# A change to a kernel

A Trainium2 kernel in raw Bass. Each change is traced through the code before it is run; then its result is given, and at the end why.

## The inputs

From the reference program:

~~~python
D_MODEL = 1024
BATCH = 1
SEQ = 512
DEPTH = 1
HEAD_DIM = 64
MIX_WIDTH = D_MODEL
RWKV_WIDTH = MIX_WIDTH // 2
FOX_WIDTH = MIX_WIDTH - RWKV_WIDTH
RWKV_HEADS = RWKV_WIDTH // HEAD_DIM
FOX_HEADS = FOX_WIDTH // HEAD_DIM
DECAY_LORA = 64
AAA_LORA = 64
GATE_LORA = 128
RWKV_IN = 3 * RWKV_WIDTH + DECAY_LORA + AAA_LORA + GATE_LORA
FOX_IN = 3 * FOX_WIDTH + FOX_HEADS
IN_WIDTH = RWKV_IN + FOX_IN
RWKV_SPLITS = [RWKV_WIDTH, 2 * RWKV_WIDTH, 3 * RWKV_WIDTH,
               3 * RWKV_WIDTH + DECAY_LORA, 3 * RWKV_WIDTH + DECAY_LORA + AAA_LORA]
FOX_SPLITS = [FOX_WIDTH, 2 * FOX_WIDTH, 3 * FOX_WIDTH]
Q_BLOCK = 128
N_EXPERTS = 32
TOP_K = 4
D_FF = D_MODEL
MOE_BLOCK = 128
SWIGLU_ALPHA = 1.702
SWIGLU_LIMIT = 7.0
RMS_EPS = 1e-5
RWKV_GN_EPS = 64e-5
kernel_name = "hymba_rwkv7_fox_moe_layer"
_drawn_inputs = setup_inputs
def setup_inputs(seed: int = 0) -> dict:
    key = jax.random.key(seed)
    ks = jax.random.split(key, 25)
    L = DEPTH
    f32 = jnp.float32
    def nrm(k, shape, scale):
        return scale * jax.random.normal(k, shape, f32)
    return {
        "x": jax.random.normal(ks[0], (BATCH, SEQ, D_MODEL), f32),
        "attn_norm_g": 1.0 + nrm(ks[1], (L, D_MODEL), 0.02),
        "w_in": nrm(ks[2], (L, D_MODEL, IN_WIDTH), D_MODEL ** -0.5),
        "rwkv_mu": jax.random.uniform(ks[3], (L, RWKV_IN), f32),
        "rwkv_w0": jax.random.uniform(ks[4], (L, RWKV_WIDTH), f32, -6.0, -0.5),
        "rwkv_w_up": nrm(ks[5], (L, DECAY_LORA, RWKV_WIDTH), 0.5 * DECAY_LORA ** -0.5),
        "rwkv_a0": nrm(ks[6], (L, RWKV_WIDTH), 0.5),
        "rwkv_a_up": nrm(ks[7], (L, AAA_LORA, RWKV_WIDTH), AAA_LORA ** -0.5),
        "rwkv_g_up": nrm(ks[8], (L, GATE_LORA, RWKV_WIDTH), GATE_LORA ** -0.5),
        "rwkv_k_k": 0.85 + nrm(ks[9], (L, RWKV_WIDTH), 0.02),
        "rwkv_k_a": 1.0 + nrm(ks[10], (L, RWKV_WIDTH), 0.02),
        "rwkv_r_k": nrm(ks[11], (L, RWKV_HEADS, HEAD_DIM), 0.1),
        "rwkv_ln_w": 1.0 + nrm(ks[12], (L, RWKV_WIDTH), 0.02),
        "rwkv_ln_b": nrm(ks[13], (L, RWKV_WIDTH), 0.01),
        "fox_f_bias": jax.random.uniform(ks[14], (L, FOX_HEADS), f32, 1.0, 4.0),
        "fox_out_g": 1.0 + nrm(ks[15], (L, FOX_WIDTH), 0.02),
        "w_out": nrm(ks[16], (L, MIX_WIDTH, D_MODEL), MIX_WIDTH ** -0.5),
        "ffn_norm_g": 1.0 + nrm(ks[17], (L, D_MODEL), 0.02),
        "router_w": nrm(ks[18], (L, D_MODEL, N_EXPERTS), D_MODEL ** -0.5),
        "router_b": nrm(ks[19], (L, N_EXPERTS), 0.01),
        "expert_w1": nrm(ks[20], (L, N_EXPERTS, D_MODEL, 2 * D_FF), D_MODEL ** -0.5),
        "expert_b1": nrm(ks[21], (L, N_EXPERTS, 2 * D_FF), 0.01),
        "expert_w2": nrm(ks[22], (L, N_EXPERTS, D_FF, D_MODEL), D_FF ** -0.5),
        "expert_b2": nrm(ks[23], (L, N_EXPERTS, D_MODEL), 0.01),
        "final_norm_g": 1.0 + nrm(ks[24], (D_MODEL,), 0.02),
    }
def setup_inputs(seed=0):
    import zlib
    import numpy as np
    out = dict(_drawn_inputs(seed))
    spreads = {}
    factors = {'rwkv_w_up': 2.772,
     'rwkv_k_k': 3.683,
     'rwkv_ln_w': 3.328,
     'rwkv_ln_b': 6.506,
     'expert_b1': 8.0,
     'expert_b2': 8.0,
     'final_norm_g': 2.852}
    for name, (base, spread) in spreads.items():
        noise = np.random.default_rng([zlib.crc32(name.encode()), seed]).standard_normal(out[name].shape)
        drawn = base * np.exp(spread * noise) if base else spread * noise
        out[name] = __import__('jax').numpy.asarray(drawn.astype(out[name].dtype))
    for name, factor in factors.items():
        out[name] = (out[name] * factor).astype(out[name].dtype)
    return out
~~~

## The kernel

This version passes the check below. Parts that the changes do not touch are left out, as marked.

~~~python
import concourse.bass as bass
from concourse import mybir
from contextlib import ExitStack
import math
def hymba_layer(nc, x, attn_norm_g, w_in, mu, w0, w_up, a0, a_up, g_up, k_k, k_a, r_k, ln_w, ln_b,
                f_bias, out_g, w_out, ffn_norm_g, router_w, router_b, w1, b1, w2, b2, final_norm_g, out):
    f32 = mybir.dt.float32
    f32r = mybir.dt.float32r
    bf16 = mybir.dt.bfloat16
    i32 = mybir.dt.int32
    u32 = mybir.dt.uint32
    ALU = mybir.AluOpType
    ACT = mybir.ActivationFunctionType
    AX = mybir.AxisListType.X
    P = 128
    T, D = x.shape[1], x.shape[2]
    TT, KT = T // P, D // P
    H, N = r_k.shape[1], r_k.shape[2]
    HW = H * N
    JT = HW // P
# ... lines 21 to 46 left out
    LOW = 4
    DB = 1 << LOW
# ... lines 49 to 57 left out
    with ctx:
        end_of = {}
        def sb(name, shape, dt=f32):
# ... lines 61 to 65 left out
        def sem(name):
            return ctx.enter_context(nc.semaphore(name))
        slots = sb("slots", [P, CH, KT, CW])
        xs = sb("xs", [P, TT, D])
        hT = sb("hT", [P, KT, T])
# ... lines 71 to 99 left out
        fo = region(slot_flat[0], 4 * T, TT * HW).rearrange("p (b c) -> p b c", b=TT)
# ... lines 101 to 117 left out
        KAR = per_chunk(*(region(m, 0, H * 2 * C).rearrange("p (h t) -> p h t", h=H) for m in (qkf, CTf)))
        BR = per_chunk(*(region(m, o, H * C).rearrange("p (h t) -> p h t", h=H) for m, o in ((qkf, 2 * H * C), (Lf, 0))))
        MV = per_chunk(region(qkf, 3 * H * C + HW, HW), region(Lf, H * C + HW, HW))
# ... lines 121 to 124 left out
        U = per_chunk(region(fv2, TT * HW + 2 * HW, HW), region(XTf, HW, HW))
# ... lines 126 to 178 left out
        def vec(nm, j=None):
            a, n = VR[nm]
            return vecT[:, a:a + n] if j is None else vecT[:, a + j:a + j + 1]
# ... lines 182 to 191 left out
        OFF = (TT - 1) * P
# ... lines 193 to 195 left out
        DW = 2 * DB * DB
        dblock = stepm[:, 0:DW].rearrange("p (f r c) -> p f r c", f=2, c=DB)
        dprod = stepm[:, OFF + 2 * P:OFF + 4 * P].rearrange("p (f x) -> p f x", f=2)
        dinv = levmask[:, 0:LOW, :].rearrange("p l c -> p (l c)").rearrange("p (f r c) -> p f r c", f=2, c=DB)
# ... lines 200 to 261 left out
        banks = ctx.enter_context(nc.psum_tensor("banks", [P, 8, 512], f32))
        bank = [banks[:, b, :] for b in range(8)]
# ... lines 264 to 305 left out
        diag_written = [sem(f"diag_written{f}") for f in range(2)]
        diag_read = [sem(f"diag_read{f}") for f in range(2)]
# ... lines 308 to 314 stand in the diff
        state_ready = sem("state_ready")
        gn_rstd_ready = sem("gn_rstd_ready")
# ... lines 317 to 381 left out
        def put(name, b):
            plan[name] = (b, uses[b])
            uses[b] += 1
        U_ORDER = [12, 13, 14, 15, 0, 1, 2, 3, 4, 5, 6, 7, 8, 9, 10, 11, 16, 17, 18, 19, 20, 21, 22, 23, 24, 25]
        L_BEHIND = [19, 21, 23, 24]
        for tt in range(TT):
            for half in range(2):
                put(("hT", tt, half), 2 * tt + half)
        put(("vec",), 0)
        nrot = 0
        def rot(name):
            nonlocal nrot
            put(name, nrot % 8)
            nrot += 1
        for m in U_ORDER:
# ... lines 397 to 412 left out
            if m in L_BEHIND:
                for g in range(2):
                    rot(("L", L_BEHIND.index(m), g))
# ... lines 416 to 423 stand in the diff
            for lv in range(LOW, LEVELS):
                st += [("P", tt, lv, hf) for tt in pair for hf in range(2)]
                st += [("XT", tt, lv, hf) for tt in pair for hf in range(2)]
                if lv < LEVELS - 1:
                    st += [("X", tt, lv, hf) for tt in pair for hf in range(2)]
            return st
        def by_halves(pair):
            return [st for f in range(2) for st in inversion(pair) if st[-1] == f]
        def prepare(tt):
            tokens = [("vt", tt), ("bt", tt), ("kt", tt)]
            masked = [("KAR", tt, g, jj) for jj in range(2) for g in range(2)] + [("BR", tt, g) for g in range(2)]
            return [("kt", tt)] if tt == 0 else tokens + masked
        def between(a, b):
            st, taken = [], 0
            for n, stage in enumerate(a):
                st.append(stage)
                while taken * len(a) < (n + 1) * len(b) and taken < len(b):
                    st.append(b[taken])
                    taken += 1
                if stage[0] == "fox":
                    st.append(("foxT", stage[1]))
            return st
        fox_stages = [("fox", i) for i in range(FOX_STEPS)]
        rwkv_stages = [("KAR", 0, g, 0) for g in range(2)] + [("fvT", JT - 1), ("fox", 0)] + [("KAR", 0, g, 1) for g in range(2)] + [("foxT", 0)] \
# ... lines 448 to 457 stand in the diff
                        ("pos", 0), ("o", 2, 0), ("h2T", 1, 0), ("h2T", 1, 1), ("o", 2, 1), ("lg", 1),
                        ("h2T", 2, 0), ("h2T", 2, 1), ("pos", 1), ("o", 3, 0), ("lg", 2), ("h2T", 3, 0),
                        ("pos", 2), ("o", 3, 1), ("x0", 0), ("h2T", 3, 1), ("lg", 3), ("x0", 1), ("x0", 2),
                        ("pos", 3), ("x0", 3)]
# ... lines 462 to 467 left out
        for st in rwkv_stages:
            kind, tt = st[0], st[1]
            if kind == "fox":
                if tt < len(units):
                    put(("S", *units[tt]), tt % 2)
# ... lines 473 to 480 stand in the diff
            elif kind in ("X0", "P", "X", "XT"):
                put(st, 2 * (tt % 2) + nth_of[tt % 2] % 2)
# ... lines 483 to 488 stand in the diff
                put(st, 6)
# ... lines 490 to 496 stand in the diff
            b, n = plan[name]
            eng.wait_ge(bank_full[b], n + 1)
# ... lines 499 to 520 left out
        def _(sp):
            sp.dma_start(xs[:, 0, :], x[0, 0:P, :]).then_inc(x_in[0], 16)
            sp.dma_start(g1row, attn_norm_g.to_broadcast([P, D])).then_inc(g1_in, 16)
# ... lines 524 to 531 left out
            sp.dma_start(wff[:, :, :], w_in[0, :, w_in.shape[2] - H:].rearrange("(k p) f -> p k f", p=P)).then_inc(ff_in, 16)
            at = 0
            for src in (attn_norm_g, mu, w0, a0, k_k, k_a, None, out_g, ffn_norm_g):
                v = r_k[0].rearrange("h n -> (h n)") if src is None else src[0]
                n = v.shape[0] // P
                sp.dma_start(vec_rows[at:at + n, :], v.rearrange("(j p) -> j p", p=P)).then_inc(vec_in, 16)
                at += n
# ... lines 539 to 541 left out
            sp.dma_start(lnw[:, :], ln_w.to_broadcast([P, HW])).then_inc(small_in, 16)
            sp.dma_start(lnb[:, :], ln_b.to_broadcast([P, HW])).then_inc(small_in, 16)
            sp.dma_start(rw[:, :, :], router_w[0].rearrange("(k p) e -> p k e", p=P)).then_inc(small_in, 16)
            sp.dma_start(rb[:, :], router_b.to_broadcast([P, E])).then_inc(small_in, 16)
# ... lines 546 to 549 left out
            def write_blocks(j):
                sp.wait_ge(scm_ready, j + 1)
                for k in range(ND):
                    at = slice(k * DB, (k + 1) * DB)
                    sp.dma_start(diag_in[j, k].rearrange("m r c -> r m c"), L_all[at, j, :, at]).then_inc(diag_written[j // 2], 16)
            def read_blocks(f):
                sp.wait_ge(diag_written[f], 16 * 2 * ND)
                sp.dma_start(dblock[:, f].rearrange("p r c -> p (r c)"),
                             diag_in[2 * f:2 * f + 2].rearrange("j k m r c -> (j k m) (r c)")).then_inc(diag_read[f], 16)
            def write_inverses(f):
                sp.wait_ge(diag_inverted[f], 1)
                for jj in range(2):
                    sp.dma_start(diag_out[f].rearrange("k (m j g) r c -> (k m) j g (r c)", j=2, g=2)[:, jj],
                                 dinv[jj * P // 2:(jj + 1) * P // 2, f].rearrange("p r c -> p (r c)")).then_inc(inverse_written[f], 16)
                sp.wait_ge(xt_cleared, 1)
                sp.wait_ge(inverse_written[f], 16 * 2)
                for k in range(ND):
                    at = slice(k * DB, (k + 1) * DB)
# ... lines 568 to 588 left out
            sp.dma_start(g2row, ffn_norm_g.to_broadcast([P, D])).then_inc(g2_in, 16)
# ... lines 590 to 595 left out
            for r in range(FIRST):
                sp.sem_inc(raw_loaded[r], 16)
# ... lines 598 to 654 left out
        def _(pool):
            steps = [0]
            def step(ins):
                steps[0] += 1
                ins.then_inc(pool_step, 1)
                pool.wait_ge(pool_step, steps[0])
# ... lines 661 to 667 left out
            pool.sem_inc(consts_ready, 1)
# ... lines 669 to 672 left out
            pool.sem_inc(consts_ready, 1)
            def w_in_low_part(n):
                pool.wait_ge(u_hi_ready, n + 1)
                nc.gpsimd.tensor_tensor(u_lo[n % 2][:, :, :], w_in_raw[n // 2 % 2][:, :, n % 2 * P:(n % 2 + 1) * P],
                                        u_hi[n % 2][:, :, :], ALU.subtract).then_inc(u_lo_ready, 1)
# ... lines 678 to 703 left out
            step(nc.gpsimd.tensor_tensor(levmask[:, LOW:, :], blocks[:, LOW + 1:, :], blocks[:, LOW:LEVELS, :], ALU.subtract))
            w_in_low_part(5)
            pool.sem_inc(consts_ready, 1)
# ... lines 707 to 713 left out
            step(nc.gpsimd.tensor_copy(iotaE[:, :], iotaEi[:, :]))
            step(nc.gpsimd.tensor_copy(iotaO[:, :], iotaOi[:, :]))
            step(nc.gpsimd.tensor_copy(lane[:, 0:1], tokid[:, 0:1]))
# ... lines 717 to 723 stand in the diff
            pool.sem_inc(consts_ready, 1)
            w_in_low_part(6)
            w_in_low_part(7)
            step(nc.gpsimd.memset(zrow, 0.0))
            for q, rows in enumerate((h2_rows, x_sum)):
                pool.dma_start(rows[T:T + SPARE, :], zrow).then_inc(store_done[q], 16)
            for n in range(NPOS // NS):
                pool.dma_start(slot_tokens[n * NS * E:(n + 1) * NS * E, :].rearrange("(s e) a -> s e a", e=E), zero_i)\
# ... lines 732 to 745 stand in the diff
            nc.gpsimd.memset(XT.rearrange("p q f h t -> p (f q h t)"), 0.0).then_inc(xt_cleared, 1)
            def scale_y(tt):
                def heads(ap):
# ... lines 749 to 754 left out
                step(nc.gpsimd.tensor_tensor(heads(Yc), heads(Yc), gst[:, 1, :].unsqueeze(2).to_broadcast([P, H, N]), ALU.mult))
                step(nc.gpsimd.tensor_tensor(heads(Yq), heads(V[tt % 2]),
                                             bonus[:, tt, :].unsqueeze(2).to_broadcast([P, H, N]), ALU.mult))
# ... lines 758 to 763 left out
            for st in rwkv_stages:
                kind, tt = st[0], st[1]
                if kind == "X0" or kind == "P" and st[2] < LEVELS - 1:
# ... lines 767 to 770 left out
                            filled(pool, "P", tt - 2, LEVELS - 1, hf)
                    else:
                        filled(pool, *st)
# ... lines 774 to 779 stand in the diff
                    scale_y(tt - 1)
            filled(pool, "Y", TT - 1)
            pool.wait_ge(y_ready, TT)
# ... lines 783 to 796 left out
            def gather(b, q, reused=True):
                if reused:
                    pool.wait_ge(xt_full, b)
                    pool.sem_inc(waited, 1)
                nc.gpsimd.tensor_copy(idx[:, q:q + 1], idx_all[:, bass.ds(b, 1), 0]).then_inc(idx_copied, 1)
                pool.wait_ge(idx_copied, b)
                pool.sem_inc(waited, 1)
# ... lines 804 to 806 left out
            def add_rows(i, q, b, first=False):
# ... lines 808 to 814 left out
                pool.sem_inc(waited, 1)
                pool.indirect_dma_start(x_sum, bass.IndirectOffsetOnAxis(ap=idy[:, q:q + 1], axis=0),
                                        ob[0:NS, q, :], None, compute_op=ALU.add).then_inc(store_done[q], 16)
            pool.sem_inc(idy_copied, 1)
# ... lines 819 to 830 left out
            def overflow_tokens(j, q, counted):
                nc.gpsimd.tensor_copy(ovf_col[:, q:q + 1], ovf_at[:, bass.ds(j, 1)]).then_inc(ovf_offset, 1)
                pool.wait_ge(ovf_offset, counted)
                pool.sem_inc(waited, 1)
# ... lines 835 to 839 left out
                pool.sem_inc(waited, 1)
# ... lines 841 to 855 left out
        def fox_rms(act):
            act.wait_ge(fox_ms_ready, TT)
            nc.scalar.activation(fox_rms_of[:, :, :], fox_rms_of[:, :, :], ACT.Sqrt, bias=eps[:, 0:1], scale=1.0 / N)\
                .then_inc(fox_rms_ready, 1)
# ... lines 860 to 866 stand in the diff
            steps = [0]
            def step(ins):
                steps[0] += 1
                ins.then_inc(act_step, 1)
                act.wait_ge(act_step, steps[0])
# ... lines 872 to 879 left out
            def h_high_part(tt):
                for half in range(2):
                    filled(act, "hT", tt, half)
                    nc.scalar.copy(h_hi[:, half * 4:half * 4 + 4, tt * P:(tt + 1) * P],
                                   bank[plan[("hT", tt, half)][0]].rearrange("p (k t) -> p k t", k=4)).then_inc(h_hi_ready, 1)
# ... lines 885 to 901 left out
            def v_transposed(j):
# ... lines 903 to 907 left out
                nc.scalar.copy(foxv[:, :, j * P:(j + 1) * P], bank[plan[("fvT", j)][0]][:, :].rearrange("p (t c) -> p t c", t=TT))\
                    .then_inc(free_of(("fvT", j)), 1)
            def bonus_out(j):
                filled(act, "bonus", j)
                nc.scalar.copy(bonus[:, :, 2 * j:2 * j + 2], bank[plan[("bonus", j)][0]][:, 0:2 * TT].rearrange("p (t g) -> p t g", g=2))\
# ... lines 913 to 915 left out
            for i, m in enumerate(U_ORDER):
# ... lines 917 to 919 left out
                src = bank[plan[("u", m)][0]][:, :]
# ... lines 921 to 925 left out
                elif m < 18:
                    nc.scalar.mul(fqk[:, 0, m - 14, :], src, float(N) ** -0.5).then_inc(free_of(("u", m)), 1)
# ... lines 928 to 935 left out
                if m == 13:
# ... lines 937 to 939 left out
                    act.sem_inc(lora_ready, 1)
# ... lines 941 to 946 left out
                if m == 3:
                    act.wait_ge(consts_ready, 3)
                    for j in range(JT):
                        for nm, dst, bias in (("z", decay_s, "w0"), ("a", aT, "a0")):
                            filled(act, nm, j)
                            nc.scalar.activation(dst[:, j, :], bank[plan[(nm, j)][0]][:, :], ACT.Sigmoid,
                                                 bias=vec(bias, j)).then_inc(free_of((nm, j)), 1)
                if m == 11:
                    for tt in range(TT):
                        filled(act, "g", tt)
                        nc.scalar.copy(G[:, tt, :], bank[plan[("g", tt)][0]][:, :]).then_inc(free_of(("g", tt)), 1)
# ... lines 958 to 974 left out
                if m - 1 in L_BEHIND:
                    bonus_out(L_BEHIND.index(m - 1))
# ... lines 977 to 979 left out
            def exponentials(i):
                qb, h = units[i]
                keys = (qb + 1) * P
                act.wait_ge(negmax_ready, i + 1)
                if i >= 2:
                    filled(act, "PT", *units[i - 2])
                nc.scalar.activation(fP[:, i % 2, 0:keys], bank[i % 2][:, 0:keys], ACT.Exp, bias=nmx[:, i:i + 1],
                                     accum_out=rsum[:, i:i + 1]).then_inc(free_of(("S", qb, h)), 1)
# ... lines 988 to 1000 stand in the diff
            def y_deviation(tt):
                act.wait_ge(gn_var_ready, tt + 1)
# ... lines 1003 to 1011 left out
            for st in rwkv_stages:
                kind, tt, q = st[0], st[1], st[1] % 2
                if kind == "fox":
                    fox_step(tt)
                    continue
                if kind == "foxT":
                    fox_turn(tt)
# ... lines 1019 to 1024 stand in the diff
                    move(st, four_heads(Xm[:, q], st[2]), ps)
                elif kind == "X":
# ... lines 1027 to 1033 left out
                elif kind == "o":
                    if st == ("o", TT - 1, 1):
                        filled(act, "o", TT - 1, 0)
                        act.sem_inc(hi_ready, FIRST)
# ... lines 1038 to 1055 left out
                elif kind == "h2T" and st[2] == 1:
                    move(st, hT[:, 4:8, turned_in(tt)], ps.rearrange("p (k t) -> p k t", k=4))
                    if tt == TT - 1:
                        act.wait_ge(gain_ready, 2)
                        nc.scalar.mul(h2row[:, tt, :], h2row[:, tt, :], ss[:, tt:tt + 1]).then_inc(rows_scaled, 1)
# ... lines 1061 to 1067 left out
                elif kind in ("bt", "kt"):
                    if tt == 2:
                        filled(act, "state", tt - 2)
# ... lines 1071 to 1073 left out
                elif kind == "MV":
                    move(st, MV[tt], ps)
                elif kind == "Y" and tt >= 2:
                    y_deviation(tt)
                elif kind == "yT":
                    if tt == 0:
                        act.wait_ge(ct_ready, 2 * NC * (LEVELS - LOW))
                    move(st, hT[:, 0:JT, tt * P:(tt + 1) * P], ps.rearrange("p (j t) -> p j t", j=JT))
# ... lines 1082 to 1088 left out
            def scale_rows(q, b, stores, i, n_after, src=y_banks):
                act.wait_ge(store_done[q], stores * 16)
                wait_used(act, i, n_after)
                nc.scalar.mul(ob[0:NS, q, :].rearrange("p (h f) -> p h f", h=2), src,
# ... lines 1093 to 1121 left out
            act.sem_inc(y_scaled, 1)
# ... lines 1123 to 1128 left out
            for u in range(3, UNITS):
                if u == 4:
                    act.wait_ge(gT_full, 1)
                    nc.scalar.copy(gatesT[:, :], bank[6][0:3 * E, :]).then_inc(gatesT_split, 1)
# ... lines 1133 to 1146 left out
            act.dma_start(gfin, final_norm_g.rearrange("(a d) -> a d", a=1).to_broadcast([P, D])).then_inc(gfin_in, 16)
# ... lines 1148 to 1177 left out
        def _(pe):
# ... lines 1179 to 1185 left out
            pe.sem_inc(unit_used, HI + FIRST)
# ... lines 1187 to 1197 left out
            end(nc.tensor.transpose(ps[:, 0:vrow], vec_rows[:, :], ident[0:vrow, 0:vrow]), "vec")
# ... lines 1199 to 1231 left out
            for i, m in enumerate(U_ORDER):
# ... lines 1233 to 1257 left out
                if m in L_BEHIND:
                    lower_products(L_BEHIND.index(m))
                    bonus_products(L_BEHIND.index(m))
# ... lines 1261 to 1263 left out
            def scores_of_two(i):
                qb, j = units[i][0], units[i][1] // 2
# ... lines 1266 to 1278 left out
            def transposes(i):
                qb, h = units[i]
# ... lines 1281 to 1285 left out
            def values(i):
                qb, h = units[i]
                ps = bank[3]
# ... lines 1289 to 1299 left out
            def fo_transposes(qb):
                ps = begin("foT", qb)
                pe.wait_ge(fo_ready, qb + 1)
                for j in range(JT):
                    ins = nc.tensor.transpose(ps[:, j * P:(j + 1) * P], fo[:, qb, j * P:(j + 1) * P], ident[:, :])
                end(ins, "foT", qb)
            def fox_step(i):
                if i < len(units) and i % 2 == 0:
                    scores_of_two(i)
            def fox_turn(i):
                if 1 <= i <= len(units):
# ... lines 1311 to 1318 stand in the diff
                for j in range(JT):
                    ins = nc.tensor.transpose(ps[:, j * P:(j + 1) * P], src(j), ident[:, :])
# ... lines 1321 to 1332 left out
            def first_tokens(tt):
                if tt == 0:
                    for b in range(6, 8):
                        pe.wait_ge(bank_free[b], uses[b])
                    pe.sem_inc(xt_full, 1)
# ... lines 1338 to 1342 left out
                for k in range(KT):
                    ins = nc.tensor.matmul(bank[6 + k // 4][:, (k % 4) * NS:(k % 4 + 1) * NS], h2row[:, tt, k * P:(k + 1) * P],
# ... lines 1345 to 1349 left out
            for st in rwkv_stages:
                kind, tt, q = st[0], st[1], st[1] % 2
                if kind == "fox":
                    fox_step(tt)
                    continue
                if kind == "foxT":
                    fox_turn(tt)
# ... lines 1357 to 1362 stand in the diff
                    pe.wait_ge(xt_in[st[2]], 16 * ND)
                    for n in range(4):
# ... lines 1365 to 1399 left out
                elif kind == "KAR":
                    if st[2] == 0:
                        continue
# ... lines 1403 to 1411 left out
                elif kind == "BR":
                    if st[2] == 0:
                        continue
# ... lines 1415 to 1421 left out
                elif kind == "MV":
# ... lines 1423 to 1654 left out
        def _(dve):
            steps = [0]
            def step(ins):
                steps[0] += 1
                ins.then_inc(dve_step, 1)
                dve.wait_ge(dve_step, steps[0])
            tensor_tensor, tensor_scalar = nc.vector.tensor_tensor, nc.vector.tensor_scalar
            def heads_of(ap):
                return ap.rearrange("p (h v) -> p h v", h=H)
# ... lines 1664 to 1680 left out
            def take_transposed(name, tt, half):
                filled(dve, name, tt, half)
                b = plan[(name, tt, half)][0]
                nc.vector.tensor_copy(hT[:, half * 4:half * 4 + 4, turned_in(tt)],
                                      bank[b][:, :].rearrange("p (k t) -> p k t", k=4)).then_inc(free_of((name, tt, half)), 1)
            def split_transposed(tt):
                for half in range(2):
                    dve.wait_ge(h_hi_ready, 2 * tt + half + 1)
                    k = slice(half * 4, half * 4 + 4)
                    tensor_tensor(h_lo[:, k, tt * P:(tt + 1) * P],
                                  bank[plan[("hT", tt, half)][0]].rearrange("p (k t) -> p k t", k=4),
                                  h_hi[:, k, tt * P:(tt + 1) * P], ALU.subtract).then_inc(free_of(("hT", tt, half)), 1)
                    emptied(dve, "hT", tt, half)
                    dve.sem_inc(h_lo_ready, 1)
            dve.sem_inc(lo_ready, FIRST + RAW)
# ... lines 1696 to 1701 left out
            nc.vector.tensor_copy(vecT[:, 0:vrow], bank[0][:, 0:vrow]).then_inc(free_of(("vec",)), 1)
            emptied(dve, "vec")
            step(tensor_scalar(one_minus_ka, vec("ka"), -1.0, 1.0, ALU.mult, ALU.add))
            dve.sem_inc(vec_ready, 1)
# ... lines 1706 to 1710 left out
            tensor_tensor(ff_lo[:, :, :], wff[:, :, :], ff_hi[:, :, :], ALU.subtract).then_inc(ff_split, 1)
            dve.wait_ge(consts_ready, 2)
            def mix(nth, m):
# ... lines 1714 to 1722 left out
                nc.vector.scalar_tensor_tensor(dst, dst, vec("mu", m), cur, ALU.mult, ALU.add).then_inc(mixed, 1)
                dve.wait_ge(mixed, nth + 1)
            def take_squares(j):
# ... lines 1726 to 1729 left out
                dve.sem_inc(kksum_ready, 1)
            rwkv_order = [m for m in U_ORDER if m < 14]
            for nth, m in enumerate(rwkv_order):
                mix(nth, m)
                if m == 0:
# ... lines 1735 to 1737 left out
                    tensor_scalar(fz[0], bank[plan[("ff",)][0]][0:H, :], fb[:, 0:1], None, ALU.add).then_inc(free_of(("ff",)), 1)
                    emptied(dve, "ff")
                if m == 2:
                    step(tensor_scalar(fz[2], fz[0], 0.0, None, ALU.min))
                    dve.wait_ge(ffln_ready, 1)
                    step(tensor_tensor(fz[2], fz[1], fz[2], ALU.subtract))
                    step(nc.vector.memset(fz[0], 1.0))
                    step(nc.vector.tensor_tensor_scan(cf, fz[0], fz[2], 0.0, ALU.mult, ALU.add))
                if m == 3:
                    for g in range(2):
                        step(nc.vector.tensor_copy(cb[:, g, :], cf[:, :]))
                        step(tensor_tensor(cf[:, :], cf[:, :], cb[:, g, :], ALU.subtract))
# ... lines 1750 to 1754 left out
                if m < 4 or m > 7:
                    continue
# ... lines 1757 to 1764 left out
                step(tensor_tensor(dc, dc, mid[:, j, :].unsqueeze(2).to_broadcast([P, NC, C]), ALU.subtract))
                step(tensor_tensor(dend[:, j, 0:NC - 1], dc[:, 0:NC - 1, C - 1], mid[:, j, 1:NC], ALU.add))
                tensor_tensor(ds, dc, ds, ALU.subtract).then_inc(cum_ready, 1)
                step(tensor_scalar(BK[:, j, :, 0:C], BK[:, j, :, C:2 * C], vec("kk", j), None, ALU.mult))
                tensor_tensor(AR[:, j, :, 0:C], BK[:, j, :, 0:C], BK[:, j, :, 0:C], ALU.mult).then_inc(kksq_ready, 1)
            def take_lower(j):
                dve.wait_ge(elem_done, j + 1)
                for g in range(2):
                    filled(dve, "L", j, g)
                    tensor_tensor(L_all[:, j, g::2], bank[plan[("L", j, g)][0]].rearrange("p (q t) -> p q t", q=NC),
                                  maskSC[:, 0:C].unsqueeze(1).to_broadcast([P, NC, C]),
                                  ALU.mult).then_inc(free_of(("L", j, g)), 1)
                    emptied(dve, "L", j, g)
                dve.sem_inc(scm_ready, 1)
            for j in range(JT):
# ... lines 1780 to 1791 left out
                step(tensor_scalar(a_, a_, vec("ka", j), one_minus_ka[:, j:j + 1], ALU.mult, ALU.add))
                step(tensor_tensor(K_, K_, a_, ALU.mult))
                step(nc.vector.scalar_tensor_tensor(a_, R_, vec("rk", j), K_, ALU.mult, ALU.mult))
# ... lines 1795 to 1799 left out
            def finish_fox(qb):
                dve.wait_ge(values_done, H * (qb + 1))
                u0 = qb * H
                emptied(dve, "S", qb, H - 1)
# ... lines 1804 to 1809 stand in the diff
                    dve.wait_ge(diag_written[1], 16 * 2 * ND)
                step(tensor_tensor(heads_of(fsq), f, f, ALU.mult))
                nc.vector.tensor_reduce(fox_rms_of[:, qb, :], heads_of(fsq), AX, ALU.add).then_inc(fox_ms_ready, 1)
                dve.wait_ge(fox_ms_ready, qb + 1)
            def scale_fox(qb):
                f = heads_of(fo[:, qb, :])
                if qb == 0:
                    dve.wait_ge(fox_rms_ready, 1)
                    step(nc.vector.reciprocal(fox_rms_of[:, :, :], fox_rms_of[:, :, :]))
                tensor_tensor(f, f, per_head(fox_rms_of[:, qb, :]), ALU.mult).then_inc(fo_ready, 1)
# ... lines 1820 to 1822 left out
            def fox_step(i):
                if i < len(units) and i % 2 == 0:
                    for n in (i, i + 1):
                        filled(dve, "S", *units[n])
                        nc.vector.tensor_reduce(nmx[:, n:n + 1], bank[n % 2][:, 0:(units[n][0] + 1) * P], AX, ALU.max,
                                                negate=True).then_inc(negmax_ready, 1)
            def fox_turn(i):
                if 1 <= i <= len(units):
                    filled(dve, "PT", *units[i - 1])
                    if i >= 3:
                        dve.wait_ge(values_done, i - 2)
                    keys = (units[i - 1][0] + 1) * P
                    nc.vector.tensor_copy(fPT[:, (i - 1) % 2, 0:keys], bank[2][:, 0:keys])\
# ... lines 1836 to 1843 stand in the diff
                tensor_tensor(w_lo[n % LO][:, :, :], raw[n % RAW], w_hi[n % HI][:, :, :], ALU.subtract).then_inc(lo_ready, 1)
            def set_expert(q, e):
                nc.vector.tensor_copy(sel[:, q, :].unsqueeze(2), expert_row[:, bass.ds(e, 1)].unsqueeze(1).to_broadcast([P, NS, 1]))\
                    .then_inc(sel_set, 1)
            def take_positions(tt):
                filled(dve, "pos", tt)
                ps = bank[plan[("pos", tt)][0]]
# ... lines 1851 to 1857 left out
            def take_slots(tt):
                step(nc.vector.scalar_tensor_tensor(slotm[:, tt, :], pos[:, tt, :], float(E), iotaE[:, :], ALU.mult, ALU.add))
                step(tensor_tensor(slotk[:, tt], onehot[:, tt], slotm[:, tt].unsqueeze(1).to_broadcast([P, TOPK, E]), ALU.mult))
# ... lines 1861 to 1865 left out
            def dense_gates(tt):
                step(tensor_tensor(slotk[:, tt], onehot[:, tt], gates_of[:, tt].unsqueeze(2).to_broadcast([P, TOPK, E]), ALU.mult))
                step(nc.vector.tensor_reduce(all_gates[:, tt, 0, :], slotk[:, tt].rearrange("p k e -> p e k"), AX, ALU.add))
                nc.vector.tensor_copy(all_gates[:, tt, 1:3, :], all_gates[:, tt, 0:1, :].to_broadcast([P, 2, E])).then_inc(gates_set, 1)
            def parity(ap, g):
                return ap.rearrange("p (j g) t -> p j g t", g=2)[:, :, g, :]
            def four(ap):
                return ap.rearrange("p (h t) -> p h t", h=4)
# ... lines 1874 to 1897 stand in the diff
                    if tt == len(units):
                        dve.wait_ge(l_moved, 1)
# ... lines 1900 to 1902 left out
                    continue
                ps = bank[plan[st][0]][:, :] if st in plan else None
                if kind == "XT":
# ... lines 1906 to 1912 left out
                    tensor_tensor(x, x, four(ps), ALU.subtract).then_inc(free_of(st), 1)
                elif kind == "KAR":
                    g, jj = st[2], st[3]
                    filled(dve, *st)
                    if 0 < tt < NC - 1:
                        filled(dve, "Y", tt - 1)
                    tensor_tensor(parity(KAR[tt][:, 4 * jj:4 * jj + 4, :], g), ps.rearrange("p (h t) -> p h t", h=2),
                                  maskSC[:, :].unsqueeze(1).to_broadcast([P, 2, 2 * C]), ALU.mult).then_inc(free_of(st), 1)
                    emptied(dve, *st)
                    dve.sem_inc(scores_masked, 1)
                    if st in (("KAR", 1, 0, 0), ("KAR", 2, 0, 0)):
                        y_scale(tt - 1)
                elif kind == "BR":
                    filled(dve, *st)
                    tensor_tensor(parity(BR[tt], st[2]), four(ps), maskSC[:, C:2 * C].unsqueeze(1).to_broadcast([P, 4, C]),
                                  ALU.mult).then_inc(free_of(st), 1)
                    emptied(dve, *st)
                    dve.sem_inc(scores_masked, 1)
                elif kind == "U":
                    filled(dve, *st)
                    tensor_scalar(U[tt], ps, -1.0, None, ALU.mult).then_inc(free_of(st), 1)
                elif kind == "state":
# ... lines 1935 to 1939 left out
                    for g in range(2):
                        r = slice(g * N, (g + 1) * N)
                        ins = tensor_tensor(ST[r, :, r], STt[r], dend[r, :, tt:tt + 1].to_broadcast([N, JT, N]), ALU.mult)
                    ins.then_inc(state_ready, 1)
                    step(tensor_tensor(STc, STt, dend[:, :, tt:tt + 1].to_broadcast([P, JT, N]), ALU.mult))
                elif kind == "Y":
                    filled(dve, *st)
                    y, yc, yq = heads_of(ps), heads_of(Yc), heads_of(Yq)
# ... lines 1948 to 1950 left out
                    if tt > 0:
                        filled(dve, "yT", tt - 1)
                    tensor_tensor(yc, y, per_head(mean), ALU.subtract).then_inc(free_of(st), 1)
# ... lines 1954 to 1958 left out
                elif kind == "o":
# ... lines 1960 to 1963 left out
                    if st == ("o", TT - 1, 1):
# ... lines 1965 to 1968 left out
                        dve.sem_inc(gain_ready, 1)
# ... lines 1970 to 1974 left out
                    if st == ("o", 2, 1):
                        dve.wait_ge(bias_split, 1)
                        tensor_tensor(b1r[E:2 * E, :], biasrows[E:2 * E, :], b1r[E:2 * E, :], ALU.subtract).then_inc(bias_split, 1)
# ... lines 1978 to 1981 left out
                    if st == ("o", 2, 1):
                        dve.wait_ge(b2_split, 2)
                        for half in range(2):
                            lo = b2r[E:2 * E, half * CW:(half + 1) * CW]
                            tensor_tensor(lo, b2_half[half][E:2 * E], lo, ALU.subtract).then_inc(b2_split, 1)
# ... lines 1987 to 2013 left out
            def x_low(b, first=False):
                dve.wait_ge(x_hi_ready, b + 1)
                tensor_tensor(x_lo[:, :, :].rearrange("p (b k) s -> p b k s", b=2), first_turned if first else turned,
                              x_hi[:, :, :].rearrange("p (b k) s -> p b k s", b=2), ALU.subtract).then_inc(x_lo_ready, 1)
            def act_low(b, lo=a_lo, hi=a_hi):
                dve.wait_ge(a_hi_ready, b + 1)
                tensor_tensor(lo[:, :, :].rearrange("p (b k) s -> p b k s", b=2), turned,
                              hi[:, :, :].rearrange("p (b k) s -> p b k s", b=2), ALU.subtract).then_inc(a_lo_ready, 1)
# ... lines 2022 to 2064 left out
            def overflow_tables():
# ... lines 2066 to 2076 left out
                dve.sem_inc(tables_ready, 1)
# ... lines 2078 to 2091 left out
            for u in range(2, UNITS):
                low_part_of(0, UNITS + u)
                if u == 4:
                    dve.wait_ge(gatesT_split, 1)
                    lo = gatesT[2 * E:3 * E, :]
                    tensor_tensor(lo, bank[6][2 * E:3 * E, :], lo, ALU.subtract).then_inc(gatesT_split, 1)
# ... lines 2098 to 2161 left out
    for i, (shape, dtype) in enumerate(_OUTS):
# ... lines 2163 to 2168 left out
~~~

## The check

Each version is built for the chip and then run in the instruction-level simulator with its race detector on. The run must end, and the outputs must be finite and agree with the reference within bounds. A version can fail by a data race, a semaphore race, a deadlock, NaN or inf, wrong values, a read of memory that it has not written, or a refusal by the build. The simulator fills memory that was never written with NaN and refuses most reads of bytes that still belong to an earlier tile.

## Change 1, to the kernel above

~~~diff
--- before.py
+++ after.py
@@ -308,7 +308,6 @@
         diag_inverted = [sem(f"diag_inverted{f}") for f in range(2)]
         inverse_written = [sem(f"inverse_written{f}") for f in range(2)]
         xt_cleared = sem("xt_cleared")
-        identity_set = sem("identity_set")
         l_moved = sem("l_moved")
         xt_in = [sem(f"xt_in{f}") for f in range(2)]
         ct_ready = sem("ct_ready")
@@ -416,8 +415,7 @@
                 rot(("bonus", L_BEHIND.index(m)))
         units = [(qb, h) for qb in range(TT) for h in range(H)]
         uses_before_fox = list(uses)
-        FOX_NORM = len(units) + 2
-        FOX_STEPS = FOX_NORM + TT + 1
+        FOX_STEPS = len(units) + 2
         FOX_ALONE = 4
         def inversion(pair):
             st = [("X0", tt, hf) for tt in pair for hf in range(2)]
@@ -448,10 +446,15 @@
             + [("fox", 1)] + [("BR", 0, g) for g in range(2)] + [("foxT", 1)] + [("fox", 2)] + [("vt", 0), ("bt", 0)] + [("foxT", 2)] \
             + [("fox", 3), ("foxT", 3)]
         rwkv_stages += between(fox_stages[FOX_ALONE:], by_halves((0, 1)))
-        rwkv_stages += between(inversion((2, 3)),
-                               prepare(0) + [("MV", 0), ("U", 0), ("Yfrom", 0), ("state", 0), ("Y", 0)]
-                               + prepare(1) + [("MV", 1), ("U", 1), ("yT", 0), ("Yfrom", 1), ("state", 1), ("Y", 1)]
-                               + prepare(2))
+        recurrence = between(inversion((2, 3)),
+                             prepare(0) + [("MV", 0), ("U", 0), ("Yfrom", 0), ("state", 0), ("Y", 0)]
+                             + prepare(1) + [("MV", 1), ("U", 1), ("yT", 0), ("Yfrom", 1), ("state", 1), ("Y", 1)]
+                             + prepare(2))
+        for at, st in ((2, ("frms", 0)), (15, ("fscale", 0)), (17, ("fscale", 1)), (19, ("foT", 0)), (21, ("fscale", 2)),
+                       (23, ("foT", 1)), (25, ("fscale", 3)), (27, ("foT", 2)), (30, ("foT", 3))):
+            recurrence.insert(at, st)
+        assert recurrence.index(("Y", 0)) < recurrence.index(("foT", 0)) < recurrence.index(("foT", TT - 1)) < recurrence.index(("yT", 0))
+        rwkv_stages += recurrence
         rwkv_stages += [("MV", 2)] + between(prepare(3), [("U", 2), ("Yfrom", 2), ("state", 2), ("yT", 1), ("Y", 2)])
         rwkv_stages += [("MV", 3), ("U", 3), ("o", 0, 0), ("Yfrom", 3), ("o", 0, 1), ("yT", 2), ("Y", 3),
                         ("o", 1, 0), ("h2T", 0, 0), ("h2T", 0, 1), ("o", 1, 1), ("lg", 0), ("yT", 3),
@@ -473,8 +476,6 @@
             elif kind == "foxT":
                 if 1 <= tt <= len(units):
                     put(("PT", *units[tt - 1]), 2)
-                if tt > FOX_NORM:
-                    put(("foT", tt - FOX_NORM - 1), 2)
             elif kind in ("X0", "P", "X", "XT") and tt < 2:
                 put(st, 4 + 2 * tt + nth_of[tt] % 2)
                 nth_of[tt] += 1
@@ -483,6 +484,8 @@
                 nth_of[tt % 2] += 1
             elif kind == "fvT":
                 put(st, 7)
+            elif kind == "foT":
+                put(st, 6 + tt % 2)
             elif kind == "Yfrom":
                 put(("Y", tt), 7)
             elif kind in ("U", "state", "yT"):
@@ -490,7 +493,7 @@
             elif kind in ("vt", "bt", "kt", "KAR", "BR", "MV") and tt < 3:
                 put(st, 4 + nth_of["p"] % (4 if tt == 0 and kind in ("KAR", "BR") else 2))
                 nth_of["p"] += 1
-            elif kind not in ("Y", "x0"):
+            elif kind not in ("Y", "x0", "frms", "fscale"):
                 put(st, nth_of["r"] % 6)
                 nth_of["r"] += 1
         def filled(eng, *name):
@@ -717,7 +720,6 @@
             step(nc.gpsimd.tensor_tensor(lane[:, 1:2], lane[:, 0:1], iotaS[:, E - 1:E], ALU.mult))
             step(nc.gpsimd.memset(dinv, 0.0))
             select(dinv, [[0, 2], [1, DB], [-1, DB]], ALU.not_equal, 1.0, 0, 0)
-            pool.sem_inc(identity_set, 1)
             step(nc.gpsimd.memset(zero_i, 0))
             step(nc.gpsimd.iota(zero_i[:, :, 0], pattern=[[0, E]], base=T, channel_multiplier=1))
             step(nc.gpsimd.tensor_copy(tok_gate[:, :, :, 0], tokid[:, :].unsqueeze(2).to_broadcast([P, TT, TOPK])))
@@ -732,14 +734,17 @@
                     .then_inc(zeros_stored, 16)
             for n in range(8, len(U_ORDER)):
                 w_in_low_part(n)
+            def substitute(f, s):
+                rest = dprod[:, f, 0:s * (DB - s)].rearrange("p (r c) -> p r c", r=s)
+                shape = [P, s, DB - s]
+                step(nc.gpsimd.tensor_tensor(rest, dblock[:, f, 0:s, s:s + 1].to_broadcast(shape),
+                                             dinv[:, f, s:s + 1, s:].to_broadcast(shape), ALU.mult))
+                step(nc.gpsimd.tensor_tensor(dinv[:, f, 0:s, s:], dinv[:, f, 0:s, s:], rest, ALU.subtract))
+                if s == 1:
+                    pool.sem_inc(diag_inverted[f], 1)
             pool.wait_ge(diag_read[0], 16)
             for s in range(DB - 1, 0, -1):
-                rest = dprod[:, 0, 0:s * (DB - s)].rearrange("p (r c) -> p r c", r=s)
-                shape = [P, s, DB - s]
-                step(nc.gpsimd.tensor_tensor(rest, dblock[:, 0, 0:s, s:s + 1].to_broadcast(shape),
-                                             dinv[:, 0, s:s + 1, s:].to_broadcast(shape), ALU.mult))
-                step(nc.gpsimd.tensor_tensor(dinv[:, 0, 0:s, s:], dinv[:, 0, 0:s, s:], rest, ALU.subtract))
-            pool.sem_inc(diag_inverted[0], 1)
+                substitute(0, s)
             pool.wait_ge(elem_done, JT)
             for tt in range(TT):
                 filled(pool, "g", tt)
@@ -774,6 +779,11 @@
                     nc.gpsimd.tensor_tensor(CT[:, tt % 2, 4 * hf:4 * hf + 4].rearrange("p (j g) t -> p j g t", g=2), L_halves[hf][:, tt],
                                             levmask[:, lv, :].unsqueeze(1).unsqueeze(1).to_broadcast([C, 2, 2, C]), ALU.mult)\
                         .then_inc(ct_ready, 1)
+                if kind == "fox" and 7 <= tt < 7 + DB // 2:
+                    if tt == 7:
+                        pool.wait_ge(diag_read[1], 16)
+                    for s in range(DB - 1 - 2 * (tt - 7), max(DB - 3 - 2 * (tt - 7), 0), -1):
+                        substitute(1, s)
                 if kind == "yT" and tt >= 2:
                     scale_y(tt)
                 if st in (("KAR", 1, 0, 0), ("KAR", 2, 0, 0)):
@@ -860,7 +870,7 @@
         def fox_out_T(act, qb):
             filled(act, "foT", qb)
             for j in range(JT):
-                ins = nc.scalar.mul(hT[:, JT + j, qb * P:(qb + 1) * P], bank[2][:, j * P:(j + 1) * P], vec("og", j))
+                ins = nc.scalar.mul(hT[:, JT + j, qb * P:(qb + 1) * P], bank[6 + qb % 2][:, j * P:(j + 1) * P], vec("og", j))
             ins.then_inc(free_of(("foT", qb)), 1)
         @block.scalar
         def _(act):
@@ -988,13 +998,9 @@
             def fox_step(i):
                 if i < len(units) and i % 2 == 0:
                     exponentials(i)
-                if i == FOX_NORM:
-                    fox_rms(act)
             def fox_turn(i):
                 if i < len(units) and i % 2 == 0:
                     exponentials(i + 1)
-                if i > FOX_NORM:
-                    fox_out_T(act, i - FOX_NORM - 1)
             def move(name, dst, src):
                 filled(act, *name)
                 nc.scalar.copy(dst, src).then_inc(free_of(name), 1)
@@ -1019,6 +1025,12 @@
                     continue
                 if kind == "fvT":
                     v_transposed(tt)
+                    continue
+                if kind == "frms":
+                    fox_rms(act)
+                    continue
+                if kind == "foT":
+                    fox_out_T(act, tt)
                     continue
                 ps = bank[plan[st][0]][:, :] if st in plan else None
                 if kind == "X0":
@@ -1311,8 +1323,6 @@
                     transposes(i - 1)
                 if 2 <= i < len(units) + 2:
                     values(i - 2)
-                if i > FOX_NORM:
-                    fo_transposes(i - FOX_NORM - 1)
             heads = [(h, h // 2, (h % 2) * N) for h in range(H)]
             def token_tile_T(st, src):
                 ps = begin(*st)
@@ -1357,6 +1367,9 @@
                     continue
                 if kind == "fvT":
                     v_transposes(tt)
+                    continue
+                if kind == "foT":
+                    fo_transposes(tt)
                     continue
                 if kind == "X0":
                     ps = begin(*st)
@@ -1804,6 +1817,8 @@
                 step(nc.vector.reciprocal(rrec[:, :], rsum[:, u0:u0 + H]))
                 f = heads_of(fo[:, qb, :])
                 tensor_tensor(f, heads_of(bank[3][:, :]), per_head(rrec[:, :]), ALU.mult).then_inc(fox_o_free, 1)
+            def fox_squares(qb):
+                f = heads_of(fo[:, qb, :])
                 dve.wait_ge(fox_o_free, qb + 1)
                 if qb == 0:
                     dve.wait_ge(l_moved, 1)
@@ -1836,8 +1851,8 @@
                         .then_inc(free_of(("PT", *units[i - 1])), 1)
                 if i > H and i % H == 1:
                     finish_fox(i // H - 1)
-                if FOX_NORM <= i < FOX_NORM + TT:
-                    scale_fox(i - FOX_NORM)
+                if i > H and i % H == 3:
+                    fox_squares(i // H - 1)
             def low_part_of(i, n):
                 wait_used(dve, i, n - LO)
                 dve.wait_ge(hi_ready, i * (2 * UNITS) + (n + 1))
@@ -1874,24 +1889,16 @@
             dve.wait_ge(consts_ready, 4)
             step(tensor_tensor(expert_row[:, :], ident[:, 0:E], ident[:, E:2 * E], ALU.add))
             tensor_tensor(rw[:, :, :], rw[:, :, :], vec("g2").unsqueeze(2).to_broadcast([P, KT, E]), ALU.mult).then_inc(rw_ready, 1)
-            def invert_blocks(part):
-                if part == 0:
-                    dve.wait_ge(identity_set, 1)
-                    dve.wait_ge(diag_read[1], 16)
-                for s in range(DB - 1 - 2 * part, max(DB - 3 - 2 * part, 0), -1):
-                    rest = dprod[:, 1, 0:s * (DB - s)].rearrange("p (r c) -> p r c", r=s)
-                    shape = [P, s, DB - s]
-                    step(tensor_tensor(rest, dblock[:, 1, 0:s, s:s + 1].to_broadcast(shape),
-                                       dinv[:, 1, s:s + 1, s:].to_broadcast(shape), ALU.mult))
-                    step(tensor_tensor(dinv[:, 1, 0:s, s:], dinv[:, 1, 0:s, s:], rest, ALU.subtract))
-                if part == DB // 2 - 1:
-                    dve.sem_inc(diag_inverted[1], 1)
             for st in rwkv_stages:
                 kind, tt, q = st[0], st[1], st[1] % 2
                 if kind == "fox":
                     fox_step(tt)
-                    if 6 <= tt < 6 + DB // 2:
-                        invert_blocks(tt - 6)
+                    continue
+                if kind == "frms":
+                    fox_squares(TT - 1)
+                    continue
+                if kind == "fscale":
+                    scale_fox(tt)
                     continue
                 if kind == "foxT":
                     fox_turn(tt)
~~~

### Trace

1. Hunks in order.
- Semaphore `identity_set` is removed.
- `FOX_NORM` is removed, and `FOX_STEPS` becomes `len(units) + 2`.
- `recurrence` gains `frms`, four `fscale` and four `foT` stages at fixed indices, with an assertion.
- Planning: `foT` leaves bank 2 for bank `6 + tt % 2`; `frms` and `fscale` take no bank.
- Pool: the `identity_set` increment goes. `substitute(f, s)` now serves f=0 before the stage loop and f=1 at fox 7 to 14, with a wait on `diag_read[1]`.
- ACT: `fox_out_T` reads bank `6 + qb % 2`; `fox_rms` and `fox_out_T` move to their own stages.
- PE: `fo_transposes` moves to `foT`.
- DVE: `finish_fox` is split, and `fox_squares` runs at `i % H == 3` and at `frms`. `scale_fox` runs at `fscale`, and `invert_blocks` is removed.

2. Fox steps. TT=4 and H=8 give 32 units, so fox runs 0 to 33. `values(i - 2)` ends with values(31) at foxT 33. `finish_fox` fires at i=9, 17, 25, 33 for qb 0 to 3. `fox_squares` fires at 11, 19, 27 for qb 0 to 2; 35 no longer exists, and `frms` calls `fox_squares(TT - 1)`. All four blocks are covered once. The split half begins with `dve.wait_ge(fox_o_free, qb + 1)`, so the `fo` write has landed before it is squared.

3. Stage indices. With LEVELS=7, LOW=4 (C=128), `inversion((2, 3))` has 4+12+12+8=36 stages and the other list 1+5+9+6+9=30. `between` gives X0(2,0), kt0, X0(2,1), MV0, X0(3,0), U0, X0(3,1), Yfrom0, and so on, with Y0 at 12 and yT0 at 38. After the nine inserts Y0 is at 13, foT0 at 19, foT3 at 30, U1 at 45, yT0 at 47. The assertion holds. `fscale` 0 to 3 land at 15, 17, 21, 25, each ahead of its `foT` at 19, 23, 27, 30.

4. Banks 6 and 7. Bank 6 is used by U0, state0, foT0, foT2, then U1; bank 7 by Y0, foT1, foT3, then Y1. X stages of chunks 2 and 3 use banks 0 to 3, and tokens and scores of chunk 1 use 4 and 5. Each user is put in list order, Y0 is freed by DVE at stage 13, and ACT reads `bank[6 + qb % 2]`, equal to the planned bank. `first_tokens` waits `uses[b]`, which counts the new uses itself.

5. Bank 3. `values` writes `bank[3]` without a `put`, and `finish_fox` reads it there. Previously PE waited `fo_ready` for qb 3 before the recurrence, which ordered bank 3's reuse. That wait now comes at foT3, index 30, so does a chunk 3 inversion matmul overwrite bank 3 before `finish_fox(3)` reads it? Each chunk of the first pair takes 2+6+6+4=18 puts, an even number, so with counters starting even X0(3,0) gets bank 2 (tracked by PT) and X0(3,1) bank 3, at index 7.

6. Ordering for that reuse. PE reaches X0(3,1) after U0 at index 6. U0 consumes MV[0], which ACT moves at index 4, after `frms` at index 2. There ACT executes `act.wait_ge(fox_ms_ready, TT)`, whose fourth increment is the reduce in `fox_squares(3)`, behind `dve.wait_ge(fox_o_free, qb + 1)` with value 4. That increment sits on the very instruction reading `bank[3]`. PE's wait in U is in left-out lines, but U needs the moved MV. The Trainium skill's page on PSUM says a TensorE write against a VectorE read of one bank is an error, and that matmuls start and complete in program order; the chain therefore suffices. The suspicion closes at `fox_ms_ready`.

7. Rms and scaling. ACT at `frms` waits for DVE's own `frms` stage, same index; DVE at `fscale` 0 waits `fox_rms_ready` from index 2; PE at foT waits `fo_ready`; ACT waits `filled`. Every wait points at an earlier or equal stage, so no cycle arises.

8. Pool substitution, f=1. At tt=7, s is 15, 14; at tt=10, 9, 8; at tt=14, `range(1, 0, -1)` gives s=1, and `diag_inverted[1]` is incremented after a `step` that waits for completion. For f=0 the last s is 1 too, so each semaphore is incremented once. Identity in `dinv` is written by Pool itself through `select`, before f=0 starts, so `identity_set` had no remaining waiter. The skill warns that consecutive Pool instructions are no barrier between Q7 cores; `step` waits each time.

9. Could Pool block itself? PE's X0 for half 1 waits `xt_in[1]`, which needs `diag_inverted[1]`. `between(fox_stages[4:], by_halves)` has 30 against 36: before fox 14 (n=10) 12 inversion stages are taken, and half 1 starts at the nineteenth, after fox 19 (n=15, 20 taken). Pool's `filled` on half 1 comes later than fox 14. `diag_read[1]` follows `scm_ready` from DVE's earlier loop; half 0 depends only on f=0.

10. Waits removed with `invert_blocks`. DVE no longer waits `diag_read[1]`; `fox_squares(0)` keeps `l_moved` and `diag_written[1]` before writing `fsq`. Formerly DVE met `l_moved` at foxT 9, before its last inversion at fox 13, so `l_moved` cannot depend on `diag_inverted[1]`.

11. Longer lives. `fo` now lives to foT3 and `fsq` is written once at `frms`, after kt0. Which buffers share `slot_flat[0]` or `fsq`'s bytes is in left-out lines. `fox_out_T` writes `hT[:, JT + j]` later than before, ahead of yT0 and the `o` stages. New kinds pass through the printed stage chains without matching.

12. Forecast. The riskiest access is the chunk 3 inversion matmul in bank 3 after `finish_fox(3)`; `act.wait_ge(fox_ms_ready, TT)` at `frms`, ahead of MV0 and U0, closes it. What remains is an unseen overlay of `fo` or `fsq`. The version is expected to pass.

Verdict before the run: it passes the check (chance of passing: 74 in 100).

### Result

The version passed the check. It also gave the right result on a Trainium2 chip.

## Why change 1 passed

A near version deadlocked:

~~~text
DeadlockException: Deadlock detected!
simulate(): machine quiescent with 21 timeline(s) still parked — deadlock:
  core 0 I-1099: parked on SemWait { wait: SyncWait { sync_type: semaphore, id: 100, ant_name: Some("bank_full0"), wait_mode: sem_ge_imm, wait_value: Some(29), wait_reg: None }, receive_overhead_ns: 35 }
  core 0 I-192: parked on SemWait { wait: SyncWait { sync_type: semaphore, id: 107, ant_name: Some("bank_full7"), wait_mode: sem_ge_imm, wait_value: Some(22), wait_reg: None }, receive_overhead_ns: 0 }
[cut]
~~~

From that version to this one:

~~~diff
--- before.py
+++ after.py
@@ -494,5 +494,5 @@
                 put(st, 4 + nth_of["p"] % (4 if tt == 0 and kind in ("KAR", "BR") else 2))
                 nth_of["p"] += 1
-            elif kind not in ("Y", "x0"):
+            elif kind not in ("Y", "x0", "frms", "fscale"):
                 put(st, nth_of["r"] % 6)
                 nth_of["r"] += 1
~~~

The easiest place to break is the planner. `recurrence` gains five stages with no matmul: `("frms", 0)` and four `fscale`. The planner's last branch is a catch-all: any kind not excluded gets `put(st, nth_of["r"] % 6)`, and `put` does `uses[b] += 1`. `filled` then waits `bank_full[b], n + 1`, so each planned use needs one real fill. The line that keeps this right is `elif kind not in ("Y", "x0", "frms", "fscale"):`.

The near version differs only there. Its five stages each booked a bank that PE never fills, so later users of those banks waited for counts at least one too high. The printed branches show no earlier `"r"` user in `rwkv_stages`, so if that counter starts at 0 (its start is left out), `frms` booked bank 0 and the `fscale` stages banks 1 to 4. That likely explains the wait for `bank_full0` at 29. Bank 7 lies outside `% 6`, so the `bank_full7` wait at 22 is likely a knock-on.

The rule, from the code: a stage may advance `uses` only if some engine fills that bank for it. Separately, bank 3's reuse is closed by `act.wait_ge(fox_ms_ready, TT)` before MV0 and U0.

The trace in hindsight. The deciding fact stands in step 1, "`frms` and `fscale` take no bank", but no later step tested it against the catch-all branch. The weight went to steps 5 and 6, whose bank 3 chain agrees with the code.

Step 11, "New kinds pass through the printed stage chains without matching", is false: ACT matches `frms` and `foT`, PE matches `foT`, DVE matches `frms` and `fscale`.

The recount agrees for 36 and 30 stages, the inserted indices, 18 puts per chunk, and half 1 starting after fox 19. Steps 3, 5 and 6 rest partly on left-out lines (the value of LEVELS, the starting counters, PE's wait in U). The pass settles, for this run, step 11's doubt over an overlay of `fo` or `fsq`.

To carry over. When stages that fill no PSUM bank are added to a stage list that also drives bank planning, check that every planner branch, above all a catch-all, excludes them; otherwise the planned counts run ahead of the real fills.
